# A change to a kernel

A Trainium2 kernel in Tile. Each change is traced through the code before it is run; then its result is given, and at the end why.

## The inputs

From the reference program:

~~~python
D_MODEL = 1024
BATCH = 1
SEQ = 1024
DEPTH = 2
RET_HEADS = 4
RET_HEAD_DIM = 128
RET_CHUNK = 128
DSA_HEADS = 8
DSA_HEAD_DIM = 64
DSA_PATTERNS = ((128, 1), (512, 4), (2048, 16))
DSA_BLOCK = 128
T5_BUCKETS = 32
T5_MAX_DIST = 2048
MLSTM_HEADS = 4
MLSTM_HEAD_DIM = 256
MLSTM_CHUNK = 128
MLSTM_CONV = 4
D_FF = 2816
FFN_CONV = 3
LN_EPS = 1e-5
DEEPNORM_ALPHA = (2.0 * DEPTH) ** 0.25
DEEPNORM_BETA = (8.0 * DEPTH) ** -0.25
N_EVEN = (DEPTH + 1) // 2
N_ODD = DEPTH // 2
RET_W = RET_HEADS * RET_HEAD_DIM
DSA_W = DSA_HEADS * DSA_HEAD_DIM
MIX_W_EVEN = RET_W + DSA_W
EVEN_IN = 4 * RET_W + 3 * DSA_W
EVEN_SPLITS = (RET_W, 2 * RET_W, 3 * RET_W, 4 * RET_W, 4 * RET_W + DSA_W, 4 * RET_W + 2 * DSA_W)
MLSTM_W = MLSTM_HEADS * MLSTM_HEAD_DIM
ODD_IN = 4 * MLSTM_W + 2 * MLSTM_HEADS
ODD_SPLITS = (2 * MLSTM_W, 3 * MLSTM_W, 4 * MLSTM_W)
kernel_name = "hybrid_retention_dilated_mlstm_deepnorm"
_drawn_inputs = setup_inputs
def setup_inputs(seed: int = 0) -> dict:
    key = jax.random.key(seed)
    ks = jax.random.split(key, 16)
    f32 = jnp.float32
    def nrm(k, shape, scale):
        return jax.random.normal(k, shape, f32) * scale
    d_in = D_MODEL ** -0.5
    x = nrm(ks[0], (BATCH, SEQ, D_MODEL), 1.0)
    even_scale = np.ones(EVEN_IN, np.float32)
    even_scale[2 * RET_W:3 * RET_W] = DEEPNORM_BETA
    even_scale[4 * RET_W + 2 * DSA_W:] = DEEPNORM_BETA
    even_w_in = nrm(ks[1], (N_EVEN, D_MODEL, EVEN_IN), d_in) * jnp.asarray(even_scale)
    even_w_out = nrm(ks[2], (N_EVEN, MIX_W_EVEN, D_MODEL), MIX_W_EVEN ** -0.5 * DEEPNORM_BETA)
    rel_bias = nrm(ks[3], (T5_BUCKETS, DSA_HEADS), 0.5)
    odd_scale = np.ones(ODD_IN, np.float32)
    odd_scale[2 * MLSTM_W:3 * MLSTM_W] = DEEPNORM_BETA
    odd_w_in = nrm(ks[4], (N_ODD, D_MODEL, ODD_IN), d_in) * jnp.asarray(odd_scale)
    i_bias = nrm(ks[5], (N_ODD, MLSTM_HEADS), 0.1)
    f_bias = jnp.linspace(3.0, 6.0, MLSTM_HEADS, dtype=f32) + nrm(ks[6], (N_ODD, MLSTM_HEADS), 0.1)
    odd_gate_b = jnp.concatenate([i_bias, f_bias], axis=-1)
    odd_conv_w = nrm(ks[7], (N_ODD, MLSTM_CONV, 2 * MLSTM_W), MLSTM_CONV ** -0.5)
    odd_w_out = nrm(ks[8], (N_ODD, MLSTM_W, D_MODEL), MLSTM_W ** -0.5 * DEEPNORM_BETA)
    ffn_w_up = nrm(ks[9], (DEPTH, D_MODEL, 2 * D_FF), d_in * DEEPNORM_BETA)
    ffn_conv_w = nrm(ks[10], (DEPTH, FFN_CONV, D_FF), FFN_CONV ** -0.5)
    ffn_conv_b = nrm(ks[11], (DEPTH, D_FF), 0.02)
    ffn_w_down = nrm(ks[12], (DEPTH, D_FF, D_MODEL), D_FF ** -0.5 * DEEPNORM_BETA)
    ln_g = 1.0 + nrm(ks[13], (DEPTH, 2, D_MODEL), 0.02)
    ln_b = nrm(ks[14], (DEPTH, 2, D_MODEL), 0.02)
    return {"x": x, "even_w_in": even_w_in, "even_w_out": even_w_out, "rel_bias": rel_bias, "odd_w_in": odd_w_in, "odd_gate_b": odd_gate_b, "odd_conv_w": odd_conv_w, "odd_w_out": odd_w_out, "ffn_w_up": ffn_w_up, "ffn_conv_w": ffn_conv_w, "ffn_conv_b": ffn_conv_b, "ffn_w_down": ffn_w_down, "ln_g": ln_g, "ln_b": ln_b}
def setup_inputs(seed=0):
    import zlib
    import numpy as np
    out = dict(_drawn_inputs(seed))
    spreads = {}
    factors = {'rel_bias': 7.818, 'odd_conv_w': 42.984, 'ffn_conv_b': 8.0, 'odd_w_out': 2.743}
    for name, (base, spread) in spreads.items():
        noise = np.random.default_rng([zlib.crc32(name.encode()), seed]).standard_normal(out[name].shape)
        drawn = base * np.exp(spread * noise) if base else spread * noise
        out[name] = __import__('jax').numpy.asarray(drawn.astype(out[name].dtype))
    for name, factor in factors.items():
        out[name] = (out[name] * factor).astype(out[name].dtype)
    return out
~~~

## The kernel

This version passes the check below. Parts that the changes do not touch are left out, as marked.

~~~python
import math
from contextlib import ExitStack
import numpy as np
import concourse.bass as bass
import concourse.tile as tile
from concourse import mybir
from concourse.masks import make_identity
F32 = mybir.dt.float32
F32R = mybir.dt.float32r
AF = mybir.ActivationFunctionType
ALU = mybir.AluOpType
PSUM = bass.MemoryType.PSUM
DRAM = bass.MemoryType.DRAM
P = 128
S = 1024
D = 1024
NT = S // P
KT = D // P
HALF = 512
DEPTH = 2
RET_HEADS = 4
DSA_HEADS = 8
ML_HEADS = 4
ML_DIM = 256
D_FF = 2816
NF = D_FF // P
EPS = 1e-5
ALPHA = (2.0 * DEPTH) ** 0.25
BIG = 1.0e30
VLEN = S + P - 1
GROUP = 3
LAG = 2
def shape_tables():
# ... lines 34 to 43 left out
    scale = f32(d) ** f32(-0.5)
# ... lines 45 to 49 left out
    cd = [float(x) for x in np.exp(lg * f32(P))]
    maskt = np.where(rel >= 0, 0.0, -BIG).astype(f32)
    sel = np.zeros((P, ML_HEADS * P), f32)
    for h in range(ML_HEADS):
        sel[h, h * P:(h + 1) * P] = 1.0
    ret = np.concatenate([ctab, stab, dec, qw, kw], 1).astype(f32)
    odd = np.concatenate([maskt, sel, -sel], 1).astype(f32)
    delta = S - 1 - np.arange(VLEN)
    n = np.maximum(delta, 0)
    large = 16 + (np.log(np.maximum(n, 1).astype(f32) / f32(16)) / f32(math.log(2048 / 16)) * f32(16)).astype(np.int32)
    bucket = np.where(n < 16, n, np.minimum(large, 31))
    times = ((delta >= 0) & (delta <= 128)).astype(int)
# ... lines 62 to 71 left out
class Trunk:
    def __init__(self, tc, ctx, cd):
        self.tc, self.nc, self.ctx, self.cd = tc, tc.nc, ctx, cd
        pool = lambda name, **kw: ctx.enter_context(tc.tile_pool(name=name, **kw))
        self.const = pool("const", bufs=1)
        self.opp = pool("opp", bufs=1)
        self.rawp = pool("rawp", bufs=3)
        self.wp = pool("wp", bufs=3)
        self.xp = pool("xp", bufs=8)
        self.small = pool("small", bufs=6)
        self.pj = pool("pj", bufs=2, space=PSUM)
        self.sm = pool("sm", bufs=4, space=PSUM)
        self.dram = pool("dram", bufs=1, space=DRAM)
        nc = self.nc
        self.ident = self.const.tile([P, P], F32, name="ident")
        make_identity(nc, self.ident)
        self.half = self.const.tile([P, 1], F32, name="half")
        nc.gpsimd.memset(self.half, -0.5)
        self.op_hi = self.opp.tile([P, KT, S], F32R, name="op_hi")
        self.op_lo = self.opp.tile([P, KT, S], F32R, name="op_lo")
    def pst(self, name="sm"):
        return self.sm.tile([P, HALF], F32, name=name, tag="sm")
    def split(self, raw, shape, tag, pool=None):
        nc, pool = self.nc, pool or self.wp
        hi = pool.tile(shape, F32R, name=f"{tag}h", tag=f"{tag}h")
        lo = pool.tile(shape, F32R, name=f"{tag}l", tag=f"{tag}l")
        nc.scalar.copy(out=hi, in_=raw)
        nc.vector.tensor_sub(out=lo, in0=raw, in1=hi)
        return hi, lo
    def cols(self, w, c0):
        raw = self.rawp.tile([P, KT, P], F32, name="raw", tag="raw")
        self.nc.sync.dma_start(out=raw, in_=w[:, c0:c0 + P].rearrange("(k p) c -> p k c", p=P))
        return self.split(raw, [P, KT, P], "w")
    def project(self, hl, name="pj"):
        nc = self.nc
        hi, lo = hl
        ps = self.pj.tile([P, S], F32, name=name, tag="pj")
        for h in range(2):
            c = slice(h * HALF, (h + 1) * HALF)
            for k in range(KT):
                nc.tensor.matmul(ps[:, c], lhsT=hi[:, k, :], rhs=self.op_hi[:, k, c], start=k == 0, stop=False)
                nc.tensor.matmul(ps[:, c], lhsT=hi[:, k, :], rhs=self.op_lo[:, k, c], start=False, stop=False)
                nc.tensor.matmul(ps[:, c], lhsT=lo[:, k, :], rhs=self.op_hi[:, k, c], start=False, stop=k == KT - 1)
        return ps
    def to_operand(self, xt, t):
        nc = self.nc
        c = slice(t * P, (t + 1) * P)
        for g in range(2):
            ps = self.pst("xT")
            for j in range(4):
                k = 4 * g + j
                nc.tensor.transpose(out=ps[:, j * P:(j + 1) * P], in_=xt[:, k * P:(k + 1) * P], identity=self.ident)
            v = ps.rearrange("p (j c) -> p j c", c=P)
            nc.scalar.copy(out=self.op_hi[:, 4 * g:4 * g + 4, c], in_=v)
            nc.vector.tensor_sub(out=self.op_lo[:, 4 * g:4 * g + 4, c], in0=v, in1=self.op_hi[:, 4 * g:4 * g + 4, c])
    def row_table(self, src, n, name):
        nc = self.nc
        rows = self.const.tile([P, P], F32, name=f"{name}_rows")
        for r0, ap in src:
            nc.sync.dma_start(out=rows[r0:r0 + ap.shape[0], :], in_=ap)
        ps = self.pst("rows")
        nc.tensor.transpose(out=ps[:, 0:n], in_=rows[0:n, :], identity=self.ident[0:n, 0:n])
        out = self.const.tile([P, n], F32, name=name)
        nc.vector.tensor_copy(out=out, in_=ps[:, 0:n])
        return out
    def rstd(self, var, n):
        nc = self.nc
        ve = self.small.tile([P, n], F32, name="ve", tag=f"ve{n}")
        nc.vector.tensor_scalar_add(out=ve, in0=var, scalar1=EPS)
        r = self.small.tile([P, n], F32, name="rs", tag=f"rs{n}")
        nc.gpsimd.tensor_tensor(out=r, in0=ve, in1=self.half.to_broadcast([P, n]), op=ALU.pow)
        return r
    def norm_tile(self, x, gb):
        nc = self.nc
        st = self.small.tile([P, 12], F32, name="st", tag="st")
        for h in range(2):
            nc.vector.bn_stats(out=st[:, 6 * h:6 * h + 6], in_=x[:, h * HALF:(h + 1) * HALF])
        mv = self.small.tile([P, 2], F32, name="mv", tag="mv")
        nc.vector.bn_aggr(out=mv, in_=st)
        r = self.rstd(mv[:, 1:2], 1)
        nm = self.small.tile([P, 1], F32, name="nm", tag="nm")
        nc.vector.tensor_scalar(out=nm, in0=mv[:, 0:1], scalar1=r, scalar2=-1.0, op0=ALU.mult, op1=ALU.mult)
        nc.scalar.activation(out=x, in_=x, func=AF.Identity, scale=r, bias=nm)
        nc.vector.tensor_mul(out=x, in0=x, in1=gb[0])
        nc.vector.tensor_add(out=x, in0=x, in1=gb[1])
    def load_gb(self, pool, tag, g, b):
        out = []
        for ap in (g, b):
            t = pool.tile([P, D], F32, name="gb", tag=tag)
            self.nc.sync.dma_start(out=t, in_=ap.partition_broadcast(P))
            out.append(t)
        return out
    def mixer_out(self, y, w_out, x_dram, gb_of, x_after):
        nc, tc = self.nc, self.tc
        with tc.tile_pool(name="outw", bufs=4) as dp, tc.tile_pool(name="outg", bufs=2) as gp:
            gb = self.load_gb(gp, "gb", *gb_of)
            for h in range(2):
                c = slice(h * HALF, (h + 1) * HALF)
                for k in range(KT):
                    nc.scalar.copy(out=self.op_hi[:, k, c], in_=y[k][:, c])
                    nc.vector.tensor_sub(out=self.op_lo[:, k, c], in0=y[k][:, c], in1=self.op_hi[:, k, c])
            xs = [None] * NT
            for dh in range(2):
                dc = slice(dh * HALF, (dh + 1) * HALF)
                w = []
                for kk in range(KT // 2):
                    raw = self.rawp.tile([P, 2, HALF], F32, name="raw", tag="raw")
                    nc.sync.dma_start(out=raw, in_=w_out[2 * kk * P:(2 * kk + 2) * P, dc].rearrange("(k p) c -> p k c", p=P))
                    w.append(self.split(raw, [P, 2, HALF], "d", dp))
                for t in range(NT):
                    tt = slice(t * P, (t + 1) * P)
                    if dh == 0:
                        xs[t] = self.xp.tile([P, D], F32, name="xs", tag="xs")
                        nc.sync.dma_start(out=xs[t], in_=x_dram[tt, :])
                    ps = self.pst("mix")
                    for k in range(KT):
                        hi, lo = w[k // 2]
                        hi, lo = hi[:, k % 2, :], lo[:, k % 2, :]
                        nc.tensor.matmul(ps, lhsT=self.op_hi[:, k, tt], rhs=hi, start=k == 0, stop=False)
                        nc.tensor.matmul(ps, lhsT=self.op_hi[:, k, tt], rhs=lo, start=False, stop=False)
                        nc.tensor.matmul(ps, lhsT=self.op_lo[:, k, tt], rhs=hi, start=False, stop=k == KT - 1)
                    nc.vector.scalar_tensor_tensor(out=xs[t][:, dc], in0=xs[t][:, dc], scalar=ALPHA, in1=ps, op0=ALU.mult, op1=ALU.add)
                    if dh == 1:
                        self.norm_tile(xs[t], gb)
                        if t >= LAG:
                            self.to_operand(xs[t - LAG], t - LAG)
            for t in range(NT - LAG, NT):
                self.to_operand(xs[t], t)
        return xs
    def ffn(self, layer, xs, w_up, conv_w, conv_b, w_down, gb_of, out):
        nc, tc = self.nc, self.tc
        with tc.tile_pool(name="act", bufs=4) as ap, tc.tile_pool(name="down", bufs=GROUP) as dp, \
                tc.tile_pool(name="tmp", bufs=3) as tp:
            par = self.row_table(
                [(0, conv_w.rearrange("k (f p) -> (k f) p", p=P)), (3 * NF, conv_b.rearrange("(f p) -> f p", p=P))],
                4 * NF, f"ffn{layer}")
            col = lambda k, f: par[:, k * NF + f:k * NF + f + 1]
            for g0 in range(0, NF, GROUP):
                fs = list(range(g0, min(g0 + GROUP, NF)))
                acts, downs = [], []
                for f in fs:
                    gate = self.project(self.cols(w_up, f * P), "gate")
                    t = tp.tile([P, S], F32, name="t", tag="t")
                    nc.scalar.activation(out=t, in_=gate, func=AF.Identity, scale=col(2, f), bias=col(3, f))
                    for s in (1, 2):
                        nc.vector.scalar_tensor_tensor(out=t[:, s:], in0=gate[:, :S - s], scalar=col(2 - s, f), in1=t[:, s:], op0=ALU.mult, op1=ALU.add)
                    nc.scalar.activation(out=t, in_=t, func=AF.Silu)
                    up = self.project(self.cols(w_up, D_FF + f * P), "up")
                    nc.vector.tensor_mul(out=t, in0=up, in1=t)
                    acts.append(self.split(t, [P, S], "a", ap))
                for f in fs:
                    raw = self.rawp.tile([P, D], F32, name="raw", tag="raw")
                    nc.sync.dma_start(out=raw, in_=w_down[f * P:(f + 1) * P, :])
                    downs.append(self.split(raw, [P, D], "d", dp))
                last = fs[-1] == NF - 1
                if last:
                    gb = self.load_gb(tp, "t", *gb_of)
                for t in range(NT):
                    tt = slice(t * P, (t + 1) * P)
                    for dh in range(2):
                        dc = slice(dh * HALF, (dh + 1) * HALF)
                        ps = self.pst("dn")
                        for j in range(len(fs)):
                            (ah, al), (wh, wl) = acts[j], downs[j]
                            nc.tensor.matmul(ps, lhsT=ah[:, tt], rhs=wh[:, dc], start=j == 0, stop=False)
                            nc.tensor.matmul(ps, lhsT=ah[:, tt], rhs=wl[:, dc], start=False, stop=False)
                            nc.tensor.matmul(ps, lhsT=al[:, tt], rhs=wh[:, dc], start=False, stop=j == len(fs) - 1)
                        if g0 == 0:
                            nc.vector.scalar_tensor_tensor(out=xs[t][:, dc], in0=xs[t][:, dc], scalar=ALPHA, in1=ps, op0=ALU.mult, op1=ALU.add)
                        else:
                            nc.vector.tensor_add(out=xs[t][:, dc], in0=xs[t][:, dc], in1=ps)
                    if last:
                        self.norm_tile(xs[t], gb)
                        nc.sync.dma_start(out=out[tt, :], in_=xs[t])
                        if layer + 1 < DEPTH and t >= LAG:
                            self.to_operand(xs[t - LAG], t - LAG)
                if last and layer + 1 < DEPTH:
                    for t in range(NT - LAG, NT):
                        self.to_operand(xs[t], t)
    def even_mixer(self, w_in, rel_bias, t_onehot, t_nlog, t_ret):
        nc, tc = self.nc, self.tc
        y = [None] * KT
        vd = self.dram.tile([DSA_HEADS, VLEN], F32, name="vd")
        with tc.tile_pool(name="u", bufs=8) as up:
            with tc.tile_pool(name="bias0", bufs=1) as bp:
                rb = bp.tile([32, DSA_HEADS], F32, name="rb")
                oh = bp.tile([32, VLEN], F32, name="oh")
                nl = bp.tile([DSA_HEADS, VLEN], F32, name="nl")
                nc.scalar.dma_start(out=rb, in_=rel_bias)
                nc.scalar.dma_start(out=oh, in_=t_onehot)
                nc.scalar.dma_start(out=nl, in_=t_nlog)
                for c0 in range(0, VLEN, HALF):
                    n = min(HALF, VLEN - c0)
                    ps = self.pst("bias")
                    nc.tensor.matmul(ps[0:DSA_HEADS, 0:n], lhsT=rb, rhs=oh[:, c0:c0 + n], start=True, stop=True)
                    nc.vector.scalar_tensor_tensor(out=nl[:, c0:c0 + n], in0=ps[0:DSA_HEADS, 0:n], scalar=-1.0, in1=nl[:, c0:c0 + n], op0=ALU.mult, op1=ALU.add)
                nc.scalar.dma_start(out=vd, in_=nl)
            with tc.tile_pool(name="dsa", bufs=1) as dp:
                for pair in range(DSA_HEADS // 2):
                    y[4 + pair] = self.dsa_pair(pair, w_in, up, dp, vd)
            with tc.tile_pool(name="ret", bufs=1) as rp:
                tab = rp.tile([P, 2 * S + 2 * RET_HEADS * P + RET_HEADS], F32, name="rtab")
                nc.sync.dma_start(out=tab, in_=t_ret)
                for h in range(RET_HEADS):
                    y[h] = self.ret_head(h, w_in, up, rp, tab)
        return y
    def to_tokens(self, src, dst_of):
        nc = self.nc
        for t0 in range(0, NT, 4):
            ps = self.pst("tok")
            for j in range(4):
                nc.tensor.transpose(out=ps[:, j * P:(j + 1) * P], in_=src[:, (t0 + j) * P:(t0 + j + 1) * P], identity=self.ident)
            nc.vector.tensor_copy(out=dst_of(t0), in_=ps.rearrange("p (j c) -> p j c", c=P))
    def dsa_pair(self, pair, w_in, up, dp, vd):
# ... lines 286 to 288 left out
        ps = self.project(self.cols(w_in, base + pair * P), "qd")
        qT = up.tile([P, S], F32, name="qT", tag="u")
        c3 = lambda a: a.rearrange("p (n c) -> p n c", c=P)
        nc.scalar.mul(out=c3(qT), in_=c3(ps)[:, :, ::-1], mul=-0.125)
        ps = self.project(self.cols(w_in, base + w + pair * P), "kd")
        kT = up.tile([P, S], F32, name="kT", tag="u")
        nc.vector.tensor_copy(out=kT, in_=ps)
        ps = self.project(self.cols(w_in, base + 2 * w + pair * P), "vd")
        vT = up.tile([P, S], F32, name="vT", tag="u")
        nc.scalar.copy(out=vT, in_=ps)
        v = up.tile([P, NT, P], F32, name="v", tag="u")
        self.to_tokens(vT, lambda t0: v[:, t0:t0 + 4, :])
        y = self.xp.tile([P, S], F32, name="yd", tag="xs")
        bias = []
        for hh in range(2):
            bt = dp.tile([P, S], F32, name="bias", tag="bias", bufs=2)
# ... lines 305 to 308 left out
        probs, pts = {}, {}
        def logits(i):
            n = P * (i + 1)
            ps = [self.pj.tile([P, S], F32, name="s", tag="pj") for _ in heads]
# ... lines 313 to 316 left out
            for hh in range(2):
                p = dp.tile([P, S], F32, name="p", tag="p", bufs=3)
                mn = self.small.tile([P, 1], F32, name="mn", tag="mn")
# ... lines 320 to 322 left out
                den = self.small.tile([P, 1], F32, name="den", tag="den")
                nc.scalar.activation(out=p[:, 0:n], in_=p[:, 0:n], func=AF.Exp, scale=-1.0, bias=mn, accum_out=den)
                rd = self.small.tile([P, 1], F32, name="rd", tag="rd")
# ... lines 326 to 328 left out
        def transposed(i):
            for hh in range(2):
                p = probs[i, hh]
                pt = pts[i, hh] = dp.tile([P, NT, P], F32, name="pt", tag="pt", bufs=4)
                for j0 in range(0, i + 1, 4):
                    nj = min(4, i + 1 - j0)
                    ps = self.pst("pT")
                    for j in range(j0, j0 + nj):
                        nc.tensor.transpose(out=ps[:, (j - j0) * P:(j - j0 + 1) * P], in_=p[:, j * P:(j + 1) * P], identity=self.ident)
                    eng = nc.scalar.copy if (hh + j0 // 4) % 2 else nc.vector.tensor_copy
                    eng(out=pt[:, j0:j0 + nj, :], in_=ps[:, 0:nj * P].rearrange("p (j c) -> p j c", c=P))
        def values(i):
            if i % 4 == 0:
                pts["o"] = self.pst("o")
            ps = pts["o"][:, (i % 4) * P:(i % 4 + 1) * P]
            for j in range(i + 1):
                for hh, hp in enumerate(heads):
                    nc.tensor.matmul(ps[hp, :], lhsT=v[:, j, hp], rhs=pts[i, hh][:, j, :], start=j == 0, stop=j == i)
            if i % 4 == 3:
                nc.scalar.copy(out=c3(y[:, (i - 3) * P:(i + 1) * P]), in_=c3(pts["o"])[:, :, ::-1])
# ... lines 349 to 356 left out
    def ret_head(self, h, w_in, up, rp, tab):
# ... lines 358 to 363 left out
        def rotated(c0, name):
            ps = self.project(self.cols(w_in, c0 + h * P), name)
            out = up.tile([P, S], F32, name=f"{name}T", tag="u")
            sw = up.tile([P, S], F32, name="sw", tag="u")
            nc.vector.tensor_mul(out=out, in0=ps, in1=ctab)
            nc.scalar.copy(out=sw[0:64, :], in_=ps[64:P, :])
            nc.scalar.copy(out=sw[64:P, :], in_=ps[0:64, :])
            nc.vector.tensor_mul(out=sw, in0=sw, in1=stab)
            nc.vector.tensor_add(out=out, in0=out, in1=sw)
            return out
        kT = rotated(w, "k")
        ps = self.project(self.cols(w_in, 2 * w + h * P), "vr")
        vT = up.tile([P, S], F32, name="vT", tag="u")
        nc.scalar.copy(out=vT, in_=ps)
        v = up.tile([P, NT, P], F32, name="v", tag="u")
        self.to_tokens(vT, lambda t0: v[:, t0:t0 + 4, :])
        qT = rotated(0, "q")
        qTw = up.tile([P, S], F32, name="qTw", tag="u")
        c3 = lambda a: a.rearrange("p (n c) -> p n c", c=P)
        nc.vector.tensor_mul(out=c3(qTw), in0=c3(qT), in1=qw.unsqueeze(1).to_broadcast([P, NT, P]))
        ps = self.project(self.cols(w_in, 3 * w + h * P), "g")
        gate = up.tile([P, S], F32, name="gate", tag="u")
        nc.scalar.activation(out=gate, in_=ps, func=AF.Silu)
        y = self.xp.tile([P, S], F32, name="yr", tag="xs")
        r_prev = None
        for b in range(2):
            bc = slice(b * HALF, (b + 1) * HALF)
            kt = rp.tile([P, 4, P], F32, name="kt", tag="kt", bufs=2)
# ... lines 392 to 400 left out
            sT = rp.tile([P, 4, P], F32, name="sT", tag="sT", bufs=2)
# ... lines 402 to 407 left out
            for j in range(4):
# ... lines 409 to 414 left out
                if n < NT - 1:
                    r = rp.tile([P, P], F32, name="r", tag="r", bufs=3)
# ... lines 417 to 421 left out
            st = self.small.tile([P, 4, 6], F32, name="str", tag="str")
            mv = self.small.tile([P, 4, 2], F32, name="mvr", tag="mvr")
# ... lines 424 to 427 left out
            yn = rp.tile([P, 4, P], F32, name="yn", tag="yn", bufs=2)
# ... lines 429 to 435 left out
    def odd_gates(self, w_in, gate_b, t_odd, up, gp):
        nc = self.nc
        H = ML_HEADS
        g0 = 4 * ML_HEADS * ML_DIM
        tab = gp.tile([P, (1 + 2 * H) * P], F32, name="otab")
        nc.sync.dma_start(out=tab, in_=t_odd)
        raw = self.rawp.tile([P, KT, P], F32, name="raw", tag="raw")
        nc.gpsimd.memset(raw, 0.0)
        for r0, c0 in ((0, g0), (32, g0 + H)):
            nc.sync.dma_start(out=raw[:, :, r0:r0 + H], in_=w_in[:, c0:c0 + H].rearrange("(k p) c -> p k c", p=P))
        gbias = gp.tile([P, 1], F32, name="gbias")
        nc.sync.dma_start(out=gbias[0:H, :], in_=gate_b[0:H].unsqueeze(1))
        nc.sync.dma_start(out=gbias[32:32 + H, :], in_=gate_b[H:2 * H].unsqueeze(1))
        ps = self.project(self.split(raw, [P, KT, P], "w"), "gates")
        lo, mid = slice(0, H), slice(32, 32 + H)
        row = lambda n: up.tile([P, S], F32, name=n, tag="u")
        li, f, e = row("li"), row("f"), row("e")
# ... lines 453 to 463 left out
        G = row("G")
# ... lines 465 to 468 left out
        mx = gp.tile([P, S], F32, name="mx")
        nc.vector.tensor_tensor_scan(out=mx[lo], data0=m[lo], data1=G[lo], initial=0.0, op0=ALU.add, op1=ALU.max)
        mp = gp.tile([H, NT], F32, name="mp")
# ... lines 472 to 476 left out
        last = gp.tile([H, NT], F32, name="last")
# ... lines 478 to 484 left out
        gt = gp.tile([P, NT, 4, H], F32, name="gt")
# ... lines 486 to 490 left out
        aold = gp.tile([P, H, NT], F32, name="aold")
        ps = self.pst("aold")
        for h in range(H):
            nc.tensor.matmul(ps[:, h * NT:(h + 1) * NT], lhsT=tab[0:H, (1 + h) * P:(2 + h) * P], rhs=last, start=True, stop=True)
        nc.vector.tensor_copy(out=aold, in_=ps[:, 0:H * NT].rearrange("p (h n) -> p h n", h=H))
        return tab, mx, gt, aold
    def conv_silu(self, ps, out, par, f, n, taps):
        nc = self.nc
        col = lambda k: par[:, k * n + f:k * n + f + 1]
        nc.scalar.activation(out=out, in_=ps, func=AF.Copy, scale=col(taps - 1))
        for s in range(1, taps):
            nc.vector.scalar_tensor_tensor(out=out[:, s:], in0=ps[:, :S - s], scalar=col(taps - 1 - s), in1=out[:, s:], op0=ALU.mult, op1=ALU.add)
        nc.scalar.activation(out=out, in_=out, func=AF.Silu)
    def odd_mixer(self, w_in, gate_b, conv_w, t_odd):
        nc, tc = self.nc, self.tc
        y = []
        par = self.row_table([(0, conv_w.rearrange("k (f p) -> (k f) p", p=P))], 64, "oddconv")
        with tc.tile_pool(name="ou", bufs=9) as up, tc.tile_pool(name="og", bufs=1) as gp:
            gates = self.odd_gates(w_in, gate_b, t_odd, up, gp)
            for h in range(ML_HEADS):
                y += self.ml_head(h, w_in, par, gates, up, gp)
        return y
    def ml_head(self, h, w_in, par, gates, up, gp):
        nc = self.nc
        tab, mx, gt, aold = gates
        H, W = ML_HEADS, ML_HEADS * ML_DIM
        c3 = lambda a: a.rearrange("p (n c) -> p n c", c=P)
        qk = []
        for part in range(2):
            for d in range(2):
                f = part * 8 + 2 * h + d
                ps = self.project(self.cols(w_in, f * P), "qk")
                t = up.tile([P, S], F32, name="qk", tag="u")
# ... lines 524 to 526 left out
        v = gp.tile([P, NT, ML_DIM + 1], F32, name="v", tag="v")
        nc.gpsimd.memset(v[:, :, ML_DIM:], 1.0)
        for d in range(2):
            ps = self.project(self.cols(w_in, 2 * W + (2 * h + d) * P), "vm")
            vT = up.tile([P, S], F32, name="vT", tag="u")
            nc.scalar.copy(out=vT, in_=ps)
            self.to_tokens(vT, lambda t0: v[:, t0:t0 + 4, d * P:(d + 1) * P])
        og, y = [], []
        for d in range(2):
            ps = self.project(self.cols(w_in, 3 * W + (2 * h + d) * P), "om")
            o = up.tile([P, S], F32, name="og", tag="u")
            nc.scalar.activation(out=o, in_=ps, func=AF.Sigmoid)
            og.append(o)
            y.append(self.xp.tile([P, S], F32, name="ym", tag="xs"))
        state = None
        for b in range(2):
            bc = slice(b * HALF, (b + 1) * HALF)
            ps = self.pst("mxb")
            nc.tensor.matmul(ps, lhsT=tab[0:H, (1 + H + h) * P:(2 + H + h) * P], rhs=mx[0:H, bc], start=True, stop=True)
            E = gp.tile([P, 4, P], F32, name="E", tag="E", bufs=2)
# ... lines 547 to 555 left out
            yb = gp.tile([P, 4, ML_DIM], F32, name="yb", tag="yb")
            for j in range(4):
                n = 4 * b + j
                c = slice(n * P, (n + 1) * P)
                num = gp.tile([P, ML_DIM + 1], F32, name="num", tag="num", bufs=2)
# ... lines 561 to 571 left out
                den = self.small.tile([P, 1], F32, name="dm", tag="dm")
# ... lines 573 to 575 left out
                rd = self.small.tile([P, 1], F32, name="rm", tag="rm")
                nc.vector.reciprocal(out=rd, in_=den)
                nc.vector.tensor_scalar_mul(out=yb[:, j, :], in0=num[:, 0:ML_DIM], scalar1=rd)
                if n < NT - 1:
# ... lines 580 to 582 left out
                    kt = gp.tile([P, ML_DIM], F32, name="ktm", tag="ktm", bufs=2)
                    nc.scalar.activation(out=kt, in_=ps[:, 0:ML_DIM], func=AF.Copy, scale=gt[:, n, 2, h:h + 1])
                    new = gp.tile([P, 2, ML_DIM + 1], F32, name="state", tag="state", bufs=2)
# ... lines 586 to 599 left out
def build(tc, a, cd, stages=("even", "ffn0", "odd", "ffn1")):
    nc = tc.nc
    with ExitStack() as ctx:
        m = Trunk(tc, ctx, cd)
        x0 = a["x"][0]
        out = a["out"][0]
        x2 = m.dram.tile([S, D], F32, name="x2")
        for t in range(NT):
            xt = m.xp.tile([P, D], F32, name="x0", tag="xs")
            nc.sync.dma_start(out=xt, in_=x0[t * P:(t + 1) * P, :])
            m.to_operand(xt, t)
        ln = lambda l, i: (a["ln_g"][l, i], a["ln_b"][l, i])
        y = m.even_mixer(a["even_w_in"][0], a["rel_bias"], a["t_onehot"], a["t_nlog"], a["t_ret"])
        xs = m.mixer_out(y, a["even_w_out"][0], x0, ln(0, 0), None)
        m.ffn(0, xs, a["ffn_w_up"][0], a["ffn_conv_w"][0], a["ffn_conv_b"][0], a["ffn_w_down"][0], ln(0, 1), x2)
        y = m.odd_mixer(a["odd_w_in"][0], a["odd_gate_b"][0], a["odd_conv_w"][0], a["t_odd"])
        xs = m.mixer_out(y, a["odd_w_out"][0], x2, ln(1, 0), None)
        m.ffn(1, xs, a["ffn_w_up"][1], a["ffn_conv_w"][1], a["ffn_conv_b"][1], a["ffn_w_down"][1], ln(1, 1), out)
_INS = ["x", "even_w_in", "even_w_out", "rel_bias", "odd_w_in", "odd_gate_b", "odd_conv_w", "odd_w_out",
        "ffn_w_up", "ffn_conv_w", "ffn_conv_b", "ffn_w_down", "ln_g", "ln_b"]
def kernel(**inputs):
    import concourse.bacc as bacc
    from concourse.bass_utils import run_bass_kernel_spmd
    tables, cd = shape_tables()
    nc = bacc.Bacc("TRN2", target_bir_lowering=False, num_devices=1)
    arrays, aps = {}, {}
    for name, arr in [(n, inputs[n]) for n in _INS] + list(tables.items()):
        arr = np.ascontiguousarray(arr)
        arrays[f"in_{name}"] = arr
        aps[name] = nc.dram_tensor(f"in_{name}", arr.shape, mybir.dt.from_np(arr.dtype), kind="ExternalInput").ap()
    aps["out"] = nc.dram_tensor("out_0", (1, S, D), F32, kind="ExternalOutput").ap()
    with tile.TileContext(nc) as tc:
        build(tc, aps, cd)
    r = run_bass_kernel_spmd(nc, [arrays], core_ids=[0])
    return r.results[0]["out_0"]
~~~

## The check

Each version is built for the chip and then run in the instruction-level simulator with its race detector on. The run must end, and the outputs must be finite and agree with the reference within bounds. A version can fail by a data race, a semaphore race, a deadlock, NaN or inf, wrong values, a read of memory that it has not written, or a refusal by the build. The simulator fills memory that was never written with NaN and refuses most reads of bytes that still belong to an earlier tile. Tile gives a tile its slot at its first write; tiles of one tag take their slots in the order in which the code first writes them, while other ready work may be reordered; a deadlock over slots is found when the kernel is built. The race detector takes semaphore waits and drains, with what follows from them, as order. Queue order serves between TensorE's matmuls and transposes, except in the row-tile case below; on another engine it does not order a compute instruction's write after an earlier compute instruction's read, whatever the distance. It also counts as data races, when nothing orders them, two engines on one PSUM bank and 32-partition quadrant, reads included; two matmuls from different row tiles of one tiling mode into one bank and quadrant; and two Pool instructions in which different Q7 cores both read or both write the same 16 partitions, the cores being counted from each operand's start partition. A wait on an engine's compute instruction covers its earlier compute instructions. Most reads of SBUF or PSUM bytes last written under another tensor's name are refused, padding included.

## Change 1, to the kernel above

~~~diff
--- before.py
+++ after.py
@@ -1,5 +1,5 @@
 import math
-from contextlib import ExitStack
+from contextlib import ExitStack, contextmanager
 import numpy as np
 import concourse.bass as bass
 import concourse.tile as tile
@@ -53,7 +53,7 @@
     for h in range(ML_HEADS):
         sel[h, h * P:(h + 1) * P] = 1.0
     ret = np.concatenate([ctab, stab, dec, qw, kw], 1).astype(f32)
-    odd = np.concatenate([maskt, sel, -sel], 1).astype(f32)
+    odd = np.concatenate([maskt, sel], 1).astype(f32)
     delta = S - 1 - np.arange(VLEN)
     n = np.maximum(delta, 0)
     large = 16 + (np.log(np.maximum(n, 1).astype(f32) / f32(16)) / f32(math.log(2048 / 16)) * f32(16)).astype(np.int32)
@@ -75,12 +75,10 @@
         pool = lambda name, **kw: ctx.enter_context(tc.tile_pool(name=name, **kw))
         self.const = pool("const", bufs=1)
         self.opp = pool("opp", bufs=1)
-        self.rawp = pool("rawp", bufs=3)
-        self.wp = pool("wp", bufs=3)
+        self.rawp = pool("rawp", bufs=4)
+        self.wp = pool("wp", bufs=7)
         self.xp = pool("xp", bufs=8)
         self.small = pool("small", bufs=6)
-        self.pj = pool("pj", bufs=2, space=PSUM)
-        self.sm = pool("sm", bufs=4, space=PSUM)
         self.dram = pool("dram", bufs=1, space=DRAM)
         nc = self.nc
         self.ident = self.const.tile([P, P], F32, name="ident")
@@ -89,6 +87,13 @@
         nc.gpsimd.memset(self.half, -0.5)
         self.op_hi = self.opp.tile([P, KT, S], F32R, name="op_hi")
         self.op_lo = self.opp.tile([P, KT, S], F32R, name="op_lo")
+    @contextmanager
+    def psum(self, wide, narrow):
+        with ExitStack() as ctx:
+            if wide:
+                self.pj = ctx.enter_context(self.tc.tile_pool(name="pj", bufs=wide, space=PSUM))
+            self.sm = ctx.enter_context(self.tc.tile_pool(name="sm", bufs=narrow, space=PSUM))
+            yield
     def pst(self, name="sm"):
         return self.sm.tile([P, HALF], F32, name=name, tag="sm")
     def split(self, raw, shape, tag, pool=None):
@@ -98,21 +103,27 @@
         nc.scalar.copy(out=hi, in_=raw)
         nc.vector.tensor_sub(out=lo, in0=raw, in1=hi)
         return hi, lo
+    def split_slab(self, raw):
+        return [self.split(raw[:, 4 * b:4 * b + 4, :], [P, 4, P], "w") for b in range(2)]
     def cols(self, w, c0):
         raw = self.rawp.tile([P, KT, P], F32, name="raw", tag="raw")
         self.nc.sync.dma_start(out=raw, in_=w[:, c0:c0 + P].rearrange("(k p) c -> p k c", p=P))
-        return self.split(raw, [P, KT, P], "w")
-    def project(self, hl, name="pj"):
-        nc = self.nc
-        hi, lo = hl
+        return self.split_slab(raw)
+    def project(self, slab, name="pj"):
+        nc = self.nc
         ps = self.pj.tile([P, S], F32, name=name, tag="pj")
         for h in range(2):
             c = slice(h * HALF, (h + 1) * HALF)
-            for k in range(KT):
-                nc.tensor.matmul(ps[:, c], lhsT=hi[:, k, :], rhs=self.op_hi[:, k, c], start=k == 0, stop=False)
-                nc.tensor.matmul(ps[:, c], lhsT=hi[:, k, :], rhs=self.op_lo[:, k, c], start=False, stop=False)
-                nc.tensor.matmul(ps[:, c], lhsT=lo[:, k, :], rhs=self.op_hi[:, k, c], start=False, stop=k == KT - 1)
+            for b in range(2):
+                self.product(ps[:, c], slab[b], (self.op_hi[:, 4 * b:4 * b + 4, c], self.op_lo[:, 4 * b:4 * b + 4, c]), b == 0, b == 1)
         return ps
+    def product(self, ps, a, b, start, stop):
+        nc = self.nc
+        (ah, al), (bh, bl) = a, b
+        for k in range(4):
+            nc.tensor.matmul(ps, lhsT=ah[:, k, :], rhs=bh[:, k, :], start=start and k == 0, stop=False)
+            nc.tensor.matmul(ps, lhsT=ah[:, k, :], rhs=bl[:, k, :], start=False, stop=False)
+            nc.tensor.matmul(ps, lhsT=al[:, k, :], rhs=bh[:, k, :], start=False, stop=stop and k == 3)
     def to_operand(self, xt, t):
         nc = self.nc
         c = slice(t * P, (t + 1) * P)
@@ -149,11 +160,8 @@
         mv = self.small.tile([P, 2], F32, name="mv", tag="mv")
         nc.vector.bn_aggr(out=mv, in_=st)
         r = self.rstd(mv[:, 1:2], 1)
-        nm = self.small.tile([P, 1], F32, name="nm", tag="nm")
-        nc.vector.tensor_scalar(out=nm, in0=mv[:, 0:1], scalar1=r, scalar2=-1.0, op0=ALU.mult, op1=ALU.mult)
-        nc.scalar.activation(out=x, in_=x, func=AF.Identity, scale=r, bias=nm)
-        nc.vector.tensor_mul(out=x, in0=x, in1=gb[0])
-        nc.vector.tensor_add(out=x, in0=x, in1=gb[1])
+        nc.vector.scalar_tensor_tensor(out=x, in0=x, scalar=mv[:, 0:1], in1=gb[0], op0=ALU.subtract, op1=ALU.mult)
+        nc.vector.scalar_tensor_tensor(out=x, in0=x, scalar=r, in1=gb[1], op0=ALU.mult, op1=ALU.add)
     def load_gb(self, pool, tag, g, b):
         out = []
         for ap in (g, b):
@@ -193,50 +201,151 @@
                     nc.vector.scalar_tensor_tensor(out=xs[t][:, dc], in0=xs[t][:, dc], scalar=ALPHA, in1=ps, op0=ALU.mult, op1=ALU.add)
                     if dh == 1:
                         self.norm_tile(xs[t], gb)
+                        nc.sync.dma_start(out=x_after[tt, :], in_=xs[t])
                         if t >= LAG:
                             self.to_operand(xs[t - LAG], t - LAG)
             for t in range(NT - LAG, NT):
                 self.to_operand(xs[t], t)
-        return xs
-    def ffn(self, layer, xs, w_up, conv_w, conv_b, w_down, gb_of, out):
+    def combine(self, cp, tp):
+        nc = self.nc
+        q = lambda kh, th: tuple(o[:, 4 * kh:4 * kh + 4, th * HALF:(th + 1) * HALF] for o in (self.op_hi, self.op_lo))
+        b11, b21, b12, b22 = q(0, 0), q(1, 0), q(0, 1), q(1, 1)
+        new = lambda n: tuple(cp.tile([P, 4, HALF], F32R, name=f"{n}{i}") for i in "hl")
+        t1, t2, t3 = new("t1"), new("t2"), new("t3")
+        for k in range(4):
+            eng = nc.vector if k % 2 else nc.gpsimd
+            at = lambda o, i: o[i][:, k, :]
+            tmp = lambda n: tp.tile([P, HALF], F32, name=n, tag="s")
+            def put(dst, v):
+                nc.scalar.copy(out=at(dst, 0), in_=v)
+                eng.tensor_sub(out=at(dst, 1), in0=v, in1=at(dst, 0))
+            v1, v, e = tmp("v1"), tmp("v"), tmp("e")
+            eng.tensor_sub(out=v1, in0=at(b12, 0), in1=at(b11, 0))
+            eng.tensor_sub(out=e, in0=at(b12, 1), in1=at(b11, 1))
+            eng.tensor_add(out=v1, in0=v1, in1=e)
+            put(t1, v1)
+            eng.tensor_sub(out=v, in0=at(b22, 0), in1=v1)
+            eng.tensor_add(out=v, in0=v, in1=at(b22, 1))
+            put(t2, v)
+            v3, e = tmp("v3"), tmp("e")
+            eng.tensor_sub(out=v3, in0=at(b22, 0), in1=at(b12, 0))
+            eng.tensor_sub(out=e, in0=at(b22, 1), in1=at(b12, 1))
+            eng.tensor_add(out=v3, in0=v3, in1=e)
+            put(t3, v3)
+            eng.tensor_sub(out=v, in0=at(b21, 0), in1=v)
+            eng.tensor_add(out=v, in0=v, in1=at(b21, 1))
+            put(b12, v)
+        return b11, b21, b22, t1, t2, t3, b12
+    def pair_raw(self, w, c0):
+        raws = []
+        for b in range(2):
+            raw = self.rawp.tile([P, 4, 2 * P], F32, name="raw", tag="raw")
+            self.nc.sync.dma_start(out=raw, in_=w[4 * b * P:4 * (b + 1) * P, c0:c0 + 2 * P].rearrange("(k p) c -> p k c", p=P))
+            raws.append(raw)
+        return [[raws[b][:, :, a * P:(a + 1) * P] for b in range(2)] for a in range(2)]
+    def pair_direct(self, w, c0, out):
+        nc = self.nc
+        A = self.pair_raw(w, c0)
+        for a in range(2):
+            slab = [self.split(A[a][b], [P, 4, P], "w") for b in range(2)]
+            for th in range(2):
+                c = slice(th * HALF, (th + 1) * HALF)
+                ps = self.pst("up")
+                for b in range(2):
+                    self.product(ps, slab[b], (self.op_hi[:, 4 * b:4 * b + 4, c], self.op_lo[:, 4 * b:4 * b + 4, c]), b == 0, b == 1)
+                nc.scalar.copy(out=out[a][:, c], in_=ps)
+    def pair_seven(self, w, c0, out, B, tp):
+        nc = self.nc
+        b11, b21, b22, t1, t2, t3, nt4 = B
+        A = self.pair_raw(w, c0)
+        part = lambda v: self.split(v, [P, 4, P], "w")
+        tmp = lambda n: tp.tile([P, 4, P], F32, name=n, tag="s")
+        first, second = slice(0, HALF), slice(HALF, S)
+        s1, s2, s3 = tmp("s1"), tmp("s2"), tmp("s3")
+        nc.gpsimd.tensor_add(out=s1, in0=A[1][0], in1=A[1][1])
+        nc.gpsimd.tensor_sub(out=s2, in0=s1, in1=A[0][0])
+        nc.gpsimd.tensor_sub(out=s3, in0=A[0][0], in1=A[1][0])
+        c1, u2, u3, u4 = (tp.tile([P, HALF], F32, name=n, tag="c") for n in ("c1", "u2", "u3", "u4"))
+        def times(x, y):
+            ps = self.pst("up")
+            self.product(ps, part(x), y, True, True)
+            return ps
+        nc.scalar.copy(out=c1, in_=times(A[0][0], b11))
+        nc.vector.tensor_add(out=out[0][:, first], in0=c1, in1=times(A[0][1], b21))
+        nc.vector.tensor_add(out=u2, in0=c1, in1=times(s2, t2))
+        nc.vector.tensor_add(out=u3, in0=u2, in1=times(s3, t3))
+        ps = times(s1, t1)
+        nc.vector.tensor_add(out=u4, in0=u2, in1=ps)
+        nc.vector.tensor_add(out=out[1][:, second], in0=u3, in1=ps)
+        nc.vector.tensor_add(out=out[1][:, first], in0=u3, in1=times(A[1][1], nt4))
+        s4 = tmp("s4")
+        nc.gpsimd.tensor_sub(out=s4, in0=A[0][1], in1=s2)
+        nc.vector.tensor_add(out=out[0][:, second], in0=u4, in1=times(s4, b22))
+    def ffn(self, layer, x_dram, w_up, conv_w, conv_b, w_down, gb_of, out):
         nc, tc = self.nc, self.tc
-        with tc.tile_pool(name="act", bufs=4) as ap, tc.tile_pool(name="down", bufs=GROUP) as dp, \
-                tc.tile_pool(name="tmp", bufs=3) as tp:
-            par = self.row_table(
-                [(0, conv_w.rearrange("k (f p) -> (k f) p", p=P)), (3 * NF, conv_b.rearrange("(f p) -> f p", p=P))],
-                4 * NF, f"ffn{layer}")
-            col = lambda k, f: par[:, k * NF + f:k * NF + f + 1]
-            for g0 in range(0, NF, GROUP):
-                fs = list(range(g0, min(g0 + GROUP, NF)))
+        par = self.row_table(
+            [(0, conv_w.rearrange("k (f p) -> (k f) p", p=P)), (3 * NF, conv_b.rearrange("(f p) -> f p", p=P))],
+            4 * NF, f"ffn{layer}")
+        col = lambda k, f: par[:, k * NF + f:k * NF + f + 1]
+        act = self.act
+        tile4 = lambda n: self.xp.tile([P, S], F32, name=n, tag="xs")
+        with tc.tile_pool(name="comb", bufs=1) as cp, tc.tile_pool(name="tmp", bufs=3) as tp:
+            B = None
+            def pair(c0, out):
+                if B is None:
+                    self.pair_direct(w_up, c0, out)
+                else:
+                    self.pair_seven(w_up, c0, out, B, tp)
+            for f0 in range(0, NF, 2):
+                g, ts, u = [], [], []
+                g = [tile4("g") for _ in range(2)]
+                pair(f0 * P, g)
+                for i in range(2):
+                    f = f0 + i
+                    t = tile4("t")
+                    nc.scalar.activation(out=t, in_=g[i], func=AF.Identity, scale=col(2, f), bias=col(3, f))
+                    for s in (1, 2):
+                        nc.vector.scalar_tensor_tensor(out=t[:, s:], in0=g[i][:, :S - s], scalar=col(2 - s, f), in1=t[:, s:], op0=ALU.mult, op1=ALU.add)
+                    nc.scalar.activation(out=t, in_=t, func=AF.Silu)
+                    ts.append(t)
+                u = [tile4("u") for _ in range(2)]
+                pair(D_FF + f0 * P, u)
+                for i in range(2):
+                    nc.gpsimd.tensor_mul(out=u[i], in0=u[i], in1=ts[i])
+                    nc.sync.dma_start(out=act[f0 + i], in_=u[i])
+                if B is None:
+                    B = self.combine(cp, tp)
+        with tc.tile_pool(name="act", bufs=6) as ap, tc.tile_pool(name="gb", bufs=2) as gp:
+            gb = self.load_gb(gp, "gb", *gb_of)
+            sizes = [NF % GROUP] * (NF % GROUP > 0) + [GROUP] * (NF // GROUP)
+            f0 = 0
+            xs = []
+            for t in range(NT):
+                xs.append(tile4("xs"))
+                nc.sync.dma_start(out=xs[t], in_=x_dram[t * P:(t + 1) * P, :])
+            for n in sizes:
+                fs = list(range(f0, f0 + n))
+                f0 += n
                 acts, downs = [], []
                 for f in fs:
-                    gate = self.project(self.cols(w_up, f * P), "gate")
-                    t = tp.tile([P, S], F32, name="t", tag="t")
-                    nc.scalar.activation(out=t, in_=gate, func=AF.Identity, scale=col(2, f), bias=col(3, f))
-                    for s in (1, 2):
-                        nc.vector.scalar_tensor_tensor(out=t[:, s:], in0=gate[:, :S - s], scalar=col(2 - s, f), in1=t[:, s:], op0=ALU.mult, op1=ALU.add)
-                    nc.scalar.activation(out=t, in_=t, func=AF.Silu)
-                    up = self.project(self.cols(w_up, D_FF + f * P), "up")
-                    nc.vector.tensor_mul(out=t, in0=up, in1=t)
-                    acts.append(self.split(t, [P, S], "a", ap))
-                for f in fs:
+                    raw = self.rawp.tile([P, S], F32, name="raw", tag="raw")
+                    nc.sync.dma_start(out=raw, in_=act[f])
+                    acts.append(self.split(raw, [P, S], "a", ap))
                     raw = self.rawp.tile([P, D], F32, name="raw", tag="raw")
                     nc.sync.dma_start(out=raw, in_=w_down[f * P:(f + 1) * P, :])
-                    downs.append(self.split(raw, [P, D], "d", dp))
+                    downs.append([self.split(raw[:, h * HALF:(h + 1) * HALF], [P, HALF], "w") for h in range(2)])
                 last = fs[-1] == NF - 1
-                if last:
-                    gb = self.load_gb(tp, "t", *gb_of)
                 for t in range(NT):
                     tt = slice(t * P, (t + 1) * P)
                     for dh in range(2):
                         dc = slice(dh * HALF, (dh + 1) * HALF)
                         ps = self.pst("dn")
                         for j in range(len(fs)):
-                            (ah, al), (wh, wl) = acts[j], downs[j]
-                            nc.tensor.matmul(ps, lhsT=ah[:, tt], rhs=wh[:, dc], start=j == 0, stop=False)
-                            nc.tensor.matmul(ps, lhsT=ah[:, tt], rhs=wl[:, dc], start=False, stop=False)
-                            nc.tensor.matmul(ps, lhsT=al[:, tt], rhs=wh[:, dc], start=False, stop=j == len(fs) - 1)
-                        if g0 == 0:
+                            (ah, al), (wh, wl) = acts[j], downs[j][dh]
+                            nc.tensor.matmul(ps, lhsT=ah[:, tt], rhs=wh, start=j == 0, stop=False)
+                            nc.tensor.matmul(ps, lhsT=ah[:, tt], rhs=wl, start=False, stop=False)
+                            nc.tensor.matmul(ps, lhsT=al[:, tt], rhs=wh, start=False, stop=j == len(fs) - 1)
+                        if fs[0] == 0:
                             nc.vector.scalar_tensor_tensor(out=xs[t][:, dc], in0=xs[t][:, dc], scalar=ALPHA, in1=ps, op0=ALU.mult, op1=ALU.add)
                         else:
                             nc.vector.tensor_add(out=xs[t][:, dc], in0=xs[t][:, dc], in1=ps)
@@ -252,7 +361,7 @@
         nc, tc = self.nc, self.tc
         y = [None] * KT
         vd = self.dram.tile([DSA_HEADS, VLEN], F32, name="vd")
-        with tc.tile_pool(name="u", bufs=8) as up:
+        with tc.tile_pool(name="u", bufs=7) as up:
             with tc.tile_pool(name="bias0", bufs=1) as bp:
                 rb = bp.tile([32, DSA_HEADS], F32, name="rb")
                 oh = bp.tile([32, VLEN], F32, name="oh")
@@ -329,7 +438,7 @@
         def transposed(i):
             for hh in range(2):
                 p = probs[i, hh]
-                pt = pts[i, hh] = dp.tile([P, NT, P], F32, name="pt", tag="pt", bufs=4)
+                pt = pts[i, hh] = dp.tile([P, NT, P], F32, name="pt", tag="pt", bufs=3)
                 for j0 in range(0, i + 1, 4):
                     nj = min(4, i + 1 - j0)
                     ps = self.pst("pT")
@@ -437,7 +546,7 @@
         nc = self.nc
         H = ML_HEADS
         g0 = 4 * ML_HEADS * ML_DIM
-        tab = gp.tile([P, (1 + 2 * H) * P], F32, name="otab")
+        tab = gp.tile([P, (1 + H) * P], F32, name="otab")
         nc.sync.dma_start(out=tab, in_=t_odd)
         raw = self.rawp.tile([P, KT, P], F32, name="raw", tag="raw")
         nc.gpsimd.memset(raw, 0.0)
@@ -446,7 +555,7 @@
         gbias = gp.tile([P, 1], F32, name="gbias")
         nc.sync.dma_start(out=gbias[0:H, :], in_=gate_b[0:H].unsqueeze(1))
         nc.sync.dma_start(out=gbias[32:32 + H, :], in_=gate_b[H:2 * H].unsqueeze(1))
-        ps = self.project(self.split(raw, [P, KT, P], "w"), "gates")
+        ps = self.project(self.split_slab(raw), "gates")
         lo, mid = slice(0, H), slice(32, 32 + H)
         row = lambda n: up.tile([P, S], F32, name=n, tag="u")
         li, f, e = row("li"), row("f"), row("e")
@@ -493,6 +602,7 @@
         for h in range(H):
             nc.tensor.matmul(ps[:, h * NT:(h + 1) * NT], lhsT=tab[0:H, (1 + h) * P:(2 + h) * P], rhs=last, start=True, stop=True)
         nc.vector.tensor_copy(out=aold, in_=ps[:, 0:H * NT].rearrange("p (h n) -> p h n", h=H))
+        nc.vector.tensor_scalar_mul(out=mx[lo], in0=mx[lo], scalar1=-1.0)
         return tab, mx, gt, aold
     def conv_silu(self, ps, out, par, f, n, taps):
         nc = self.nc
@@ -505,7 +615,7 @@
         nc, tc = self.nc, self.tc
         y = []
         par = self.row_table([(0, conv_w.rearrange("k (f p) -> (k f) p", p=P))], 64, "oddconv")
-        with tc.tile_pool(name="ou", bufs=9) as up, tc.tile_pool(name="og", bufs=1) as gp:
+        with tc.tile_pool(name="ou", bufs=8) as up, tc.tile_pool(name="og", bufs=1) as gp:
             gates = self.odd_gates(w_in, gate_b, t_odd, up, gp)
             for h in range(ML_HEADS):
                 y += self.ml_head(h, w_in, par, gates, up, gp)
@@ -542,8 +652,8 @@
         for b in range(2):
             bc = slice(b * HALF, (b + 1) * HALF)
             ps = self.pst("mxb")
-            nc.tensor.matmul(ps, lhsT=tab[0:H, (1 + H + h) * P:(2 + H + h) * P], rhs=mx[0:H, bc], start=True, stop=True)
-            E = gp.tile([P, 4, P], F32, name="E", tag="E", bufs=2)
+            nc.tensor.matmul(ps, lhsT=tab[0:H, (1 + h) * P:(2 + h) * P], rhs=mx[0:H, bc], start=True, stop=True)
+            E = gp.tile([P, 4, P], F32, name="E", tag="E", bufs=1)
             nc.vector.tensor_tensor(out=E, in0=c3(ps), in1=tab[:, 0:P].unsqueeze(1).to_broadcast([P, 4, P]), op=ALU.add)
             for j in range(4):
                 nc.scalar.activation(out=E[:, j, :], in_=E[:, j, :], func=AF.Exp, bias=gt[:, 4 * b + j, 0, h:h + 1])
@@ -597,24 +707,30 @@
                     nc.tensor.transpose(out=ps[:, j * P:(j + 1) * P], in_=yb[:, j, d * P:(d + 1) * P], identity=self.ident)
                 nc.vector.tensor_mul(out=y[d][:, bc], in0=ps, in1=og[d][:, bc])
         return y
-def build(tc, a, cd, stages=("even", "ffn0", "odd", "ffn1")):
+def build(tc, a, cd):
     nc = tc.nc
     with ExitStack() as ctx:
         m = Trunk(tc, ctx, cd)
         x0 = a["x"][0]
         out = a["out"][0]
-        x2 = m.dram.tile([S, D], F32, name="x2")
-        for t in range(NT):
-            xt = m.xp.tile([P, D], F32, name="x0", tag="xs")
-            nc.sync.dma_start(out=xt, in_=x0[t * P:(t + 1) * P, :])
-            m.to_operand(xt, t)
+        x1, x2 = (m.dram.tile([S, D], F32, name=n) for n in ("x1", "x2"))
+        m.act = m.dram.tile([NF, P, S], F32, name="act")
         ln = lambda l, i: (a["ln_g"][l, i], a["ln_b"][l, i])
-        y = m.even_mixer(a["even_w_in"][0], a["rel_bias"], a["t_onehot"], a["t_nlog"], a["t_ret"])
-        xs = m.mixer_out(y, a["even_w_out"][0], x0, ln(0, 0), None)
-        m.ffn(0, xs, a["ffn_w_up"][0], a["ffn_conv_w"][0], a["ffn_conv_b"][0], a["ffn_w_down"][0], ln(0, 1), x2)
-        y = m.odd_mixer(a["odd_w_in"][0], a["odd_gate_b"][0], a["odd_conv_w"][0], a["t_odd"])
-        xs = m.mixer_out(y, a["odd_w_out"][0], x2, ln(1, 0), None)
-        m.ffn(1, xs, a["ffn_w_up"][1], a["ffn_conv_w"][1], a["ffn_conv_b"][1], a["ffn_w_down"][1], ln(1, 1), out)
+        ffn = lambda l, dst: m.ffn(l, x1, a["ffn_w_up"][l], a["ffn_conv_w"][l], a["ffn_conv_b"][l], a["ffn_w_down"][l], ln(l, 1), dst)
+        with m.psum(2, 4):
+            for t in range(NT):
+                xt = m.xp.tile([P, D], F32, name="x0", tag="xs")
+                nc.sync.dma_start(out=xt, in_=x0[t * P:(t + 1) * P, :])
+                m.to_operand(xt, t)
+            y = m.even_mixer(a["even_w_in"][0], a["rel_bias"], a["t_onehot"], a["t_nlog"], a["t_ret"])
+            m.mixer_out(y, a["even_w_out"][0], x0, ln(0, 0), x1)
+        with m.psum(0, 8):
+            ffn(0, x2)
+        with m.psum(2, 4):
+            y = m.odd_mixer(a["odd_w_in"][0], a["odd_gate_b"][0], a["odd_conv_w"][0], a["t_odd"])
+            m.mixer_out(y, a["odd_w_out"][0], x2, ln(1, 0), x1)
+        with m.psum(0, 8):
+            ffn(1, out)
 _INS = ["x", "even_w_in", "even_w_out", "rel_bias", "odd_w_in", "odd_gate_b", "odd_conv_w", "odd_w_out",
         "ffn_w_up", "ffn_conv_w", "ffn_conv_b", "ffn_w_down", "ln_g", "ln_b"]
 def kernel(**inputs):
~~~

### Trace

1. The diff, hunk by hunk.
- `odd` drops `-sel`; `otab` becomes `(1 + H) * P` wide; `mx` is negated in `odd_gates`; `ml_head` reads columns `(1 + h) * P`.
- `rawp` 3 to 4, `wp` 3 to 7 with 2 KiB tiles; PSUM pools move into `psum(wide, narrow)`.
- `project` uses two half slabs through `product`.
- `norm_tile` becomes two `scalar_tensor_tensor`.
- `mixer_out` stores to `x_after`, and `xs` is not returned.
- New: `combine`, `pair_raw`, `pair_direct`, `pair_seven`; `ffn` in two phases through DRAM `act`.
- Slot counts: `u` 8 to 7, `pt` 4 to 3, `ou` 9 to 8, `E` 2 to 1.
- `build`: `x1`, `x2`, `act` in DRAM, four PSUM scopes.

2. Odd table. `maskt` 128 plus `sel` 512 gives 640 columns, which is 5*128, the new `otab` width. Head 3 reads 512:640, the last block. The sign moves from `-sel` to `mx`: `mx[lo]` times -1.0 is the last instruction of `odd_gates`, after the printed scan and the `aold` matmul. `ml_head` then gets sel times (-mx), the same number. Some readers of `mx` are left out in `odd_gates`; they precede the negation in program order. No printed line contradicts it.

3. PSUM. `psum(2, 4)`: two 4 KiB tiles take 4 banks, four 2 KiB tiles take 4, so 8. `psum(0, 8)`: 8. Does `ffn` touch the closed `pj`? It calls `row_table`, `pair_direct`, `pair_seven`, `to_operand` and `pst`, never `project`. Every tile is at least a whole bank, so different tiles never share one.

4. Base space, bytes per partition. op 65536, rawp 16384, wp 7*2*2048 = 28672, xp 32768: 143360 against 135168 before, +8192. Even: `u` -4096 and `pt` -4096, net 0. Odd: `ou` -4096, `otab` -2048, `E` -2048, net 0.

5. FFN space. Phase one: `comb` has 6 tiles of 8192 = 49152; `tmp` has two tags of 3*2048 = 12288; total 204800. Const: ident 512, half 32, three row tiles 1536, tables 352+256+352, in all 3040. Small, padded to 32 bytes and six deep: about 3072. Sum 210912 against about 212992. That is tight, so a comparison helps: the passing odd phase holds 135168+36864 plus `og` tiles of 4608+4096+8224+4096+4096+2112+2048+4160+512+128+96 = 34176, which is 206208. FFN 1 has 204800, so it is smaller than a layout that builds. Phase two: 143360+49152+8192 = 200704, smaller still.

6. `project`. Half b takes k rows 4b..4b+3. Start is set only for b=0, k=0, and stop only at b=1, k=3. Each column half is its own bank, and all three products per k remain.

7. Is the seven-product algebra right? `b11,b21,b12,b22` unpack from q(0,0),q(1,0),q(0,1),q(1,1), k half first. t1 = b12-b11, t2 = b22-t1, t3 = b22-b12, nt4 = b21-t2. s1 = A21+A22, s2 = s1-A11, s3 = A11-A21, s4 = A12-s2. Outputs: C11 = A11b11+A12b21; u2 = A11b11+s2t2; u3 = u2+s3t3; u4 = u2+s1t1; C22 = u3+s1t1; C21 = u3+A22nt4; C12 = u4+s4b22. With nt4 the negative of the usual T4, that is Winograd's form exactly. The return tuple and its unpacking agree in order. Low parts are carried in every sum, so precision stays near fp32.

8. Does `put(b12, v)` destroy a live value? For each k, t1 and t3 read b12[k] before it, and the f0=0 gate and up products precede `combine` in code; Tile tracks these write-after-read pairs. Later products use b12 only as nt4, and the next `to_operand` rewrites all of `op_hi` and `op_lo`.

9. Tag "s" in `combine`, 3 slots. First writes are v1, e, v, v3, e. v1, e and v fill the slots; v3 takes the first e's slot, free after the v1 add; the second e takes v1's, free after v and t1 are made. v lasts to `put(b12, v)`. The next k's v1 waits only on earlier work. No cycle.

10. `pair_seven`. Tag "s": s1, s2, s3 fill; s4 comes after the s1 product and uses s1's slot. Tag "c": c1, u2, u3, then u4 takes c1's, whose last reader is the u2 add. Four `tile()` calls made at once are harmless, since a slot is given at first write. Raw: 2 of 4 slots per pair. `wp`: a part serves one product, so 7 slots turn over.

11. Operand rules. Pool instructions touch only SBUF, all starting at partition 0, so each core keeps its own partitions. The Trainium skill's PSUM page allows a VectorE instruction one PSUM tensor input; each add has c1, u2, u3 or u4 in SBUF and one `ps`. F32R low halves written by Pool are 4-byte like the vector ones; the Trainium skill does not say more on that dtype there.

12. `xp`, 8 slots. Each f0 pair first-writes g, g, t, t, u, u: 6. The next g pair takes the remaining two, and the next t pair takes slots freed by earlier tiles. Phase two's 8 `xs` wait for the last `u` stores, which were issued before them. No circular wait.

13. Phase two. `sizes` = [1, 3 x 7] = 22. Downs: 3*2 = 6 of 7 `wp` slots; acts 3 of 6. A later group waits for earlier matmuls, which depend on nothing later. ALPHA is applied where `fs[0] == 0`, the group of one, once per tile and half.

14. DRAM. `act[f]` for f 0..21 is stored for every f before its load, under that tile; `x1` is fully stored by `mixer_out` before `ffn` loads it. FFN 1's rewrite of `act` and the second `mixer_out`'s of `x1` follow FFN 0's reads through tracked dependencies.

15. `norm_tile`: (x-mean)*g, then *r + b, equals the former result. mv and r are [P,1] scalars, written first.

16. Reduced slots. `ret_head` needs kT, v, qT, qTw and gate, five lasting, and gate reuses a finished sw within 7. `ml_head` has 4 qk, 2 vT, 2 og in 8. `E` of b=1 waits for b=0's readers. For `pt` at 3 the calling order is left out; even if `transposed(i+1)` precedes `values(i)`, the third slot takes one tile, the other waits on `values(i)`, and at i=4 its two waiting `pT` tiles leave room among 4 `sm` slots for `o`.

17. Weighing. No fault was found. The riskiest new access is `put(b12, v)` into the shared operand, closed by the earlier reads in code order that Tile tracks; next are the space in FFN 1, closed by the larger passing odd phase, and the `pt` reduction. The forecast is a pass.

Verdict before the run: it passes the check (chance of passing: 83 in 100).

### Result

The version passed the check.

## Why change 1 passed

A near version deadlocked:

~~~text
DeadlockException: Deadlock detected!
Tile wh_9598 (needed by I-9600, InstTensorCopy from kernel.py::103) is waiting for a slot of tag 'wh' (without tag= or offset=, a tile's tag is its name) of pool 'wp' (bufs=7); all of that tag's slots are held by wh_9546, wh_9550, wh_9562, wh_9566, wh_9578, wh_9582, wh_9594.
Tile raw_10307 (needed by I-10308, InstDMACopy from kernel.py::110) is waiting for a slot of tag 'raw' (without tag= or offset=, a tile's tag is its name) of pool 'rawp' (bufs=4); all of that tag's slots are held by raw_10057, raw_10177, raw_10242, raw_9592.
If the tiles on a line above must be live at the same time, raise bufs= for their tag or give some of them another tag.
[cut]
~~~

From that version to this one (the hunks that bear on the fault; one other is left out):

~~~diff
--- before.py
+++ after.py
@@ -323,6 +318,5 @@
         with tc.tile_pool(name="act", bufs=6) as ap, tc.tile_pool(name="gb", bufs=2) as gp:
             gb = self.load_gb(gp, "gb", *gb_of)
-            sizes = [GROUP] * (NF // GROUP)
-            sizes[-1] += NF % GROUP
+            sizes = [NF % GROUP] * (NF % GROUP > 0) + [GROUP] * (NF // GROUP)
             f0 = 0
             xs = []
~~~

The place closest to breaking is the slot count of `wp` in the second phase of `ffn`. Each `f` appends `[self.split(raw[:, h * HALF:(h + 1) * HALF], [P, HALF], "w") for h in range(2)]` to `downs`: two `wh` and two `wl` tiles, live through the whole `t` loop, because each `t` reads every `j` and both `dh`. With `bufs=7`, three `f` need 6 and fit; four need 8 and do not.

`sizes = [NF % GROUP] * (NF % GROUP > 0) + [GROUP] * (NF // GROUP)` gives one group of 1 and seven of 3, 22 in all.

The near version's `sizes[-1] += NF % GROUP` made the last group 4. Its message shows that: seven `wh` tiles, from `wh_9546` to `wh_9594`, hold every slot, and `wh_9598` is the eighth. In FFN 0 the last matmuls that read the seven tiles come at the end of the `t` loop, and their `sm` tiles take slots only after `to_operand`'s `xT` tiles of the same tag, which wait for products that need that eighth tile, so the wait is circular. `raw_9592` likely stays held because its second half is still to be split; the later `raw_10307` then waits too.

The deciding rule is in the message: a tile waits while all its tag's slots are held. The sizes come from the code. The build found it, so no program reached a chip.

The trace in hindsight. Step 13 decided it: `[1, 3 x 7] = 22`, and "6 of 7 `wp` slots", which is exactly the margin that the near version exceeded. Recounted, no step that bears on the result is false. Step 10 gives `s4` the slot of `s1`, but `s3` has its last reader earlier in the code, so its slot can be free first; either way no wait is circular. The last step ranked `put(b12, v)` as riskiest, while the run that failed points to the `wp` count; step 13 had closed that count.

Step 16 rested on left-out lines for the calling order around `pt` and for parts of `ret_head` and `ml_head`; step 2 likewise for the hidden readers of `mx`. The pass settles these in the build and the simulator, together with the space total of step 5 and the F32R operands on Pool in step 11. A chip run is not run.

To carry over. When a change splits work into uneven groups whose split tiles all stay live through one loop, multiply the largest group by the tiles each member takes per tag and compare with `bufs`: here 3 times 2 fits in 7, and 4 times 2 does not.
